# A change to a kernel

A Trainium2 kernel in raw Bass. Each change is traced through the code before it is run; then its result is given, and at the end why.

## The inputs

From the reference program:

~~~python
D_MODEL = 1024
BATCH = 1
SEQ = 512
DEPTH = 1
ATTN_HEADS = 8
HEAD_DIM = 64
ATTN_WIDTH = ATTN_HEADS * HEAD_DIM
CONV_WIDTH = D_MODEL - ATTN_WIDTH
CONV_KERNEL = 31
D_FF = 2816
FFN_KERNEL = 3
BLOCK_Q = 128
IN_WIDTH = 3 * ATTN_WIDTH + 2 * CONV_WIDTH
EPS = 1e-6
MIX_WIDTH = D_MODEL
HG_HEADS = 4
HG_DK = 128
HG_DV = 128
HG_KEY_WIDTH = HG_HEADS * HG_DK
HG_VAL_WIDTH = HG_HEADS * HG_DV
HG_CHUNK = 64
ATT_HEADS = 8
ATT_KV_HEADS = 2
ATT_GROUP = ATT_HEADS // ATT_KV_HEADS
ATT_HD = 64
ATT_Q_WIDTH = ATT_HEADS * ATT_HD
ATT_KV_WIDTH = ATT_KV_HEADS * ATT_HD
WINDOW = 128
ATT_BLOCK = 128
HG_COLS = 2 * HG_KEY_WIDTH + 2 * HG_VAL_WIDTH
ATT_COLS = ATT_Q_WIDTH + 2 * ATT_KV_WIDTH
IN_COLS = HG_COLS + ATT_COLS
CONV_W = 3
_drawn_inputs = setup_inputs
def setup_inputs(seed=0):
    out = dict(first_inputs(seed))
    for name, value in second_inputs(seed + 1).items():
        if name != "x":
            out[name + "_2"] = value
    return out
def setup_inputs(seed=0):
    import zlib
    import numpy as np
    out = dict(_drawn_inputs(seed))
    spreads = {}
    factors = {'norm1_g': 3.983,
     'q_norm_g': 8.0,
     'k_norm_g': 8.0,
     'conv_dw_b': 4.268,
     'conv_ln_g': 5.813,
     'conv_ln_b': 8.0,
     'norm2_g': 4.181,
     'ffn_dw_b': 8.0,
     'norm_mix_w_2': 3.323,
     'b_attn_2': 47.008,
     'hg_norm_w_2': 18.988,
     'sinks_2': 64.0,
     'norm_ffn_w_2': 12.406,
     'conv_b_2': 17.893,
     'final_norm_w_2': 22.957}
    for name, (base, spread) in spreads.items():
        noise = np.random.default_rng([zlib.crc32(name.encode()), seed]).standard_normal(out[name].shape)
        drawn = base * np.exp(spread * noise) if base else spread * noise
        out[name] = __import__('jax').numpy.asarray(drawn.astype(out[name].dtype))
    for name, factor in factors.items():
        out[name] = (out[name] * factor).astype(out[name].dtype)
    return out
~~~

## The kernel

This version passes the check below. Parts that the changes do not touch are left out, as marked.

~~~python
from contextlib import ExitStack
import concourse.bass as bass
from concourse import mybir
ALU = mybir.AluOpType
ACT = mybir.ActivationFunctionType
F32 = mybir.dt.float32
F32R = mybir.dt.float32r
I32 = mybir.dt.int32
AX = mybir.AxisListType
P = 128
SEQ = 512
TT = SEQ // P
DM = 1024
KD = DM // P
DFF = 2816
KF = DFF // P
NUP = KF // 2
EPS = 1e-6
CK = 31
CT = 4
PAD = CK - 1
NEG = -1e30
U_IN, U_OUT, U_UP, U_DOWN = 0, 20, 28, 72
U_IN2, U_OUT2, U_UP2, U_DOWN2, U_END = 94, 116, 124, 168, 190
C_N1, C_N2, C_NM, C_NF = 0, 8, 16, 24
C_CB, C_LG, C_LB, C_LL, C_HG = 32, 36, 40, 44, 52
C_FB, C_FB2, C_QG, C_KG, C_BA, C_FN = 53, 75, 97, 98, 99, 105
PROWS = (113, 66, 66, 124)
NPROW = 19
OUT_BANK = (0, 1, 2, 3, 6, 7, 0, 1)
AH = 8
GROUPS = ((0, 4, 1, 5), (2, 6, 3, 7))
QK_TILE = {8: 0, 9: 1, 10: 4, 11: 5, 16: 2, 17: 3, 18: 6, 19: 7}
GC = 27
FILL = (1, 3, 5, 7, 12, 17, 22, 27)
FILL_K = (4, 4) * 4 + (2, 2, 1, 2, 1) * 4
STATS = (0, 1, 4, 11, 14)
OUT_TILES = ((0, 0, 5), (1, 0, 6), (2, 0, 7), (3, 0, 0), (0, 1, 1), (1, 1, 2), (2, 1, 3), (3, 1, 4))
ZOFF = (0, 640, 1024, 512)
ZLEN = (512, 384, 256, 128)
ZW = 1280
def hybrid_blocks_kernel(
    nc, x, norm1_g, w_in, q_norm_g, k_norm_g, conv_dw_w, conv_dw_b, conv_ln_g, conv_ln_b, w_out,
    norm2_g, w_up, ffn_dw_w, ffn_dw_b, w_down, norm_mix_w_2, w_in_2, b_attn_2, lb_logits_2,
    hg_norm_w_2, sinks_2, w_out_2, norm_ffn_w_2, w_gate_2, w_up_2, conv_w_2, conv_b_2, w_down_2,
    final_norm_w_2, out,
):
    with ExitStack() as ctx:
        def sb(name, shape, dt=F32, stack=ctx):
            return stack.enter_context(nc.sbuf_tensor(name, shape, dt))
        def sem(name):
            return ctx.enter_context(nc.semaphore(name))
        xT = sb("xT", [P, KD, SEQ])
        h_hi = sb("h_hi", [P, KD, SEQ], F32R)
        h_lo = sb("h_lo", [P, KD, SEQ], F32R)
# ... lines 56 to 60 left out
        par = sb("par", [P, 4, P])
# ... lines 62 to 100 left out
            vh = sb("vh", [P, TT, SEQ], stack=mid)
            lmask = sb("lmask", [P, 7, P], I32, stack=mid)
            cmask = sb("cmask", [P, SEQ], stack=mid)
            band = sb("band", [P, 2 * P], stack=mid)
            lbt = sb("lbt", [P, 8, 4], stack=mid)
            with ExitStack() as sliding:
                sm = sb("sm", [P, 2, 4, 2 * P], stack=sliding)
                pT = sb("pT", [P, 2, 2, SEQ], stack=sliding)
                smx = sb("smx", [P, 2, 6, 4], stack=sliding)
            ee = sb("ee", [P, 3, SEQ], stack=mid)
            acc = sb("acc", [P, 2, TT, P], stack=mid)
            eb = sb("eb", [P, 3, P], stack=mid)
            kd = sb("kd", [P, 2, 3, P], stack=mid)
            qs = sb("qs", [P, 6, P], stack=mid)
            off = sb("off", [P, 2, 6, P], stack=mid)
        with ExitStack() as late:
            obuf = sb("obuf", [P, 8, SEQ], stack=late)
# ... lines 118 to 123 stand in the diff
        s_lo = sem("s_lo")
        s_used = sem("s_used")
        s_const = sem("s_const")
        s_cdve = sem("s_cdve")
        s_prow = sem("s_prow")
        s_xin = [sem(f"s_xin{t}") for t in range(TT)]
        s_g1 = sem("s_g1")
        s_g1p = sem("s_g1p")
        s_xr = sem("s_xr")
        s_xTa = sem("s_xTa")
        s_v0 = sem("s_v0")
        s_r0 = sem("s_r0")
        s_xs = sem("s_xs")
        s_pp = sem("s_pp")
        s_par = sem("s_par")
        s_xp = sem("s_xp")
        s_xT = sem("s_xT")
        s_ss0 = sem("s_ss0")
        s_x = sem("s_x")
# ... lines 143 to 153 left out
        s_hlo = sem("s_hlo")
# ... lines 155 to 256 left out
        def _(sp):
            def pair(p, src, at=None, first=False):
                slot = p % 2 if at is None else at
                if not first:
# ... lines 261 to 272 left out
            pair(0, cols(w_in, in_cols[0]), first=True)
            def row(t, r0, src, c0=0):
                sp.dma_start(prow[r0:r0 + src.shape[0], t, c0:c0 + src.shape[1]], src).then_inc(s_prow, 16)
            for r0, a in ((C_N2, norm2_g), (C_NM, norm_mix_w_2), (C_NF, norm_ffn_w_2),
# ... lines 277 to 285 left out
            pair(1, cols(w_in, in_cols[1]), first=True)
# ... lines 287 to 291 left out
            def up(gate, val, v0, u0):
                with sp.Fori(0, NUP) as i:
                    pair(u0 // 2 + 2 * i, cols(gate, 256 * i), at=(u0 // 2) % 2)
                    pair(u0 // 2 + 1 + 2 * i, cols(val, v0 + 256 * i), at=(u0 // 2 + 1) % 2)
            def down(w, u0):
                pair(u0 // 2, rows(w, 0))
                with sp.Fori(0, 5) as i:
                    pair(u0 // 2 + 1 + 2 * i, rows(w, 4 * i + 2), at=(u0 // 2 + 1) % 2)
                    pair(u0 // 2 + 2 + 2 * i, rows(w, 4 * i + 4), at=(u0 // 2) % 2)
            up(w_up, w_up, DFF, U_UP)
            down(w_down, U_DOWN)
            for n, c0 in enumerate((2560, 2048, 2304, 512, 768, 0, 256, 1024, 1280, 1536, 1792)):
# ... lines 304 to 308 left out
            for n, (t, half, bank) in enumerate(OUT_TILES):
# ... lines 310 to 314 left out
        def _(pool):
# ... lines 316 to 339 left out
            def rest(at, i=0):
                pool.wait_ge(s_hi, at + 4 * i + 1)
                down = is_down(at)
                pool.tensor_tensor(unit_view(w_lo, at, down), unit_raw(at, down),
                                   unit_view(w_hi, at, down).bitcast(F32), ALU.subtract).then_inc(s_lo, 1)
            def rests(u0, n):
                if n >= 8:
                    with pool.Fori(0, n // 4) as i:
                        for c in range(4):
                            rest(u0 + c, i)
                    u0, n = u0 + 4 * (n // 4), n % 4
                for c in range(n):
                    rest(u0 + c)
# ... lines 353 to 372 left out
            def projected(n, u0):
                for m in range(KD - 1):
                    rests(u0 + m, 1)
# ... lines 376 to 387 left out
            pool.wait_ge(s_used, U_IN2)
# ... lines 389 to 436 left out
        def _(act):
# ... lines 438 to 440 left out
            def lead(at, i=0):
                act.wait_ge(s_raw[(at // 2) % 2], 16 * (at // 4 + 1) + 16 * i)
                if at >= 4:
                    act.wait_ge(s_used, at + 4 * i - 3)
                down = is_down(at)
                act.activation(unit_view(w_hi, at, down), unit_raw(at, down), ACT.Copy).then_inc(s_hi, 1)
            for t in range(TT):
                act.wait_ge(s_xin[t], 16)
                act.activation(xs[:, t, :], xtok[:, t, :], ACT.Square, accum_out=ss0[:, t:t + 1]).then_inc(s_ss0, 1)
            lead(0)
            for half in range(2):
                act.wait_ge(s_xr, 2 * TT - 1 + half)
                act.activation(xT[:, 4 * half:4 * half + 4, (TT - 1) * P:], chunks(ps[:, 2 + half, :]),
                               ACT.Copy).then_inc(s_xTa, 1)
            act.wait_ge(s_par, 1)
            for k in range(KD):
                if k == 1:
                    lead(1)
                act.wait_ge(s_xp, k + 1)
                act.activation(h_hi[:, k, :], ps[:, 4 + k % 4, :], ACT.Copy,
                               scale=par[:, 0, C_N1 + k:C_N1 + k + 1]).then_inc(s_hhi, 1)
            lead(2)
            lead(3)
            def norm_hi(n):
# ... lines 465 to 474 stand in the diff
                    u = 4 * i + c
                    act.wait_ge(s_used, u + 1)
                    if c < 2:
                        act.activation(cy[:, 2 * i + c, :], ps[:, c, :], ACT.Sigmoid).then_inc(s_take, 1)
                    else:
                        act.activation(glu[:, 2 * i + c - 2, PAD:PAD + SEQ], ps[:, c, :], ACT.Copy).then_inc(s_take, 1)
                    lead(u + 4)
            def take_qk(u, bank):
                act.wait_ge(s_used, u + 1)
                act.activation(qk[:, QK_TILE[u], :], ps[:, bank, :], ACT.Copy).then_inc(s_take, 1)
            def square_qk(u, n):
                act.wait_ge(s_take, n)
                act.activation(sqk(u % 4), qk[:, QK_TILE[u], :], ACT.Square).then_inc(s_qsq, 1)
            def scale_root(g):
                act.wait_ge(s_qv, 5 * g + 1)
                act.activation(nvar[:, 1, :], nvar[:, 0, :], ACT.Ln).then_inc(s_qr, 1)
                act.wait_ge(s_qr, 2 * g + 1)
                act.activation(nvar[:, 1, :], nvar[:, 1, :], ACT.Exp, scale=-0.5).then_inc(s_qr, 1)
            def value(t):
                if t < TT - 1:
                    act.wait_ge(s_vt, t + 1)
                else:
                    act.wait_ge(s_used, 16)
                act.activation(vtok[:, t, :], ps[:, t, :], ACT.Copy).then_inc(s_vc, 1)
# ... lines 499 to 511 left out
            def attended_hi(p):
                act.wait_ge(s_pv, p + 1)
                act.activation(h_hi[:, p, :], ps[:, 7, :], ACT.Copy).then_inc(s_mhi, 1)
# ... lines 515 to 562 left out
            weights(7)
            for c in range(CT):
                act.wait_ge(s_ly, c + 1)
                act.activation(cy[:, c, :], cy[:, c, :], ACT.Silu, scale=par[:, 0, C_LG + c:C_LG + c + 1],
                               bias=par[:, 0, C_LB + c:C_LB + c + 1]).then_inc(s_ls, 1)
            attended_hi(3)
            for c in range(CT):
                act.wait_ge(s_ls, c + 1)
                act.activation(h_hi[:, CT + c, :], cy[:, c, :], ACT.Copy).then_inc(s_chi, 1)
            def squares(n, m):
                act.wait_ge(s_x, 8 * (n - 1) + m + 1)
                if m < 3:
                    act.wait_ge(s_stat, STATS[n])
                else:
                    act.wait_ge(s_acc, 5 * (n - 1) + m - 2)
                act.activation(sq[:, m % 2, :] if m else htmp[:, 0, :], xT[:, m, :], ACT.Square).then_inc(s_sq, 1)
            def projected(n, u0, gcol):
# ... lines 580 to 586 stand in the diff
            def ffn(lay, u0, wcol, bcol):
                def quad(i, leads, wait=True):
                    j0 = KF * lay + 2 * i
                    def tap0(c):
                        act.activation(cv[:, c, :], ps[:, c, :], ACT.Identity,
                                       scale=par[:, 1 + lay, bass.ds(2 * KF + 2 * i + c, 1)],
                                       bias=par[:, 0, bass.ds(bcol + 2 * i + c, 1)]).then_inc(s_t0, 1)
                    def silu(c):
                        act.wait_ge(s_conv, j0 + c + 1)
                        act.activation(cv[:, c, :], cv[:, c, :], ACT.Silu).then_inc(s_silu, 1)
                    def hi(c):
                        act.wait_ge(s_gv, j0 + c + 1)
                        act.activation(a_hi[:, bass.ds(2 * i + c, 1), :].rearrange("p a n -> p (a n)"),
                                       cv[:, c, :], ACT.Copy).then_inc(s_ahi, 1)
                    for c in range(4):
                        act.wait_ge(s_used, u0 + 4 * i + c + 1)
                        if c < 2:
# ... lines 604 to 610 left out
                        if c == 3:
                            hi(0)
                    hi(1)
                quad(0, lambda c: lead(u0 + 4 + c), wait=lay > 0)
                with act.Fori(1, NUP - 1) as i:
                    quad(i, lambda c: lead(u0 + 4 + c, i))
                quad(NUP - 1, lambda c: lead(u0 + 4 * NUP + c))
            def final_gain(m):
                act.wait_ge(s_sq, 8 * 3 + m + 1)
                act.activation(xT[:, m, :], xT[:, m, :], ACT.Copy, scale=par[:, 0, C_FN + m:C_FN + m + 1]).then_inc(s_gx, 1)
            def down(n, u0, more):
                with act.Fori(0, 4) as i:
                    for c in range(4):
                        act.wait_ge(s_used, u0 + 4 * i + c + 1)
                        lead(u0 + 4 + c, i)
                for c in range(16, KF - 2):
                    if c < KF - 4 or more:
                        lead(u0 + c + 4)
# ... lines 629 to 632 left out
                if more:
                    lead(u0 + KF + 2)
                    lead(u0 + KF + 3)
# ... lines 636 to 638 left out
            def bias(c):
                return par[:, 0, C_BA + c:C_BA + c + 1]
            def take(n, out_ap, in_ap, func=ACT.Copy, **kw):
                act.wait_ge(s_used, U_IN2 + n + 1)
# ... lines 643 to 651 left out
            for c in range(4):
                take(2 + c, aq[:, c, :], ps[:, c, :], ACT.Identity, bias=bias(c))
                lead(U_IN2 + 6 + c)
                if c == 1:
                    act.wait_ge(s_vtp, 1)
                    act.activation(vt2[:].rearrange("p t n -> p (t n)"), ps[:, 6, :], ACT.Copy).then_inc(s_vt2, 1)
# ... lines 658 to 660 left out
            def o_hi(n):
                b, g = n // 2, n % 2
                act.wait_ge(s_po, n + 1)
                act.activation(m_hi[:, 2 * g:2 * g + 2, b * P:(b + 1) * P],
                               ps[:, 6, 0:2 * P].rearrange("p (j q) -> p j q", j=2), ACT.Copy).then_inc(s_ohi, 1)
            def exponentials(n):
                p, w = sm[:, n % 2], smx[:, n % 2]
                lo = P if n < 2 else 0
                act.wait_ge(s_mx, 4 * n + 4)
                for a in range(4):
                    act.activation(p[:, a, lo:], p[:, a, lo:], ACT.Exp, bias=w[:, 1, a:a + 1],
# ... lines 672 to 674 left out
            for n in range(8):
# ... lines 676 to 684 left out
                for half in range(1 if n < 2 else 0, 2):
# ... lines 686 to 688 left out
                    act.activation(pT[:, n % 2, half, :], ps[:, 6 + half, :], ACT.Copy).then_inc(s_pT, 1)
# ... lines 690 to 704 left out
            def after(i):
                j, lv = i // 8, i % 8
                if lv == 2:
# ... lines 708 to 710 left out
                    act.activation(htmp[:, j % 2, :], ps[:, 6, :], ACT.Copy).then_inc(s_oc, 1)
                    act.wait_ge(s_oc, 2 * j + 1)
                    act.activation(sq[:, j % 2, :], htmp[:, j % 2, :], ACT.Square).then_inc(s_oc, 1)
            def copy_between(j):
# ... lines 715 to 717 left out
                act.activation(off[:, j % 2, 0:4, :].rearrange("p c n -> p (c n)"), ps[:, 6, :], ACT.Copy).then_inc(s_ofc, 1)
                act.activation(off[:, j % 2, 4:6, :].rearrange("p c n -> p (c n)"), ps[:, 7, 0:2 * P], ACT.Copy).then_inc(s_ofc, 1)
            for i in range(32):
# ... lines 721 to 730 left out
                if i in FILL:
                    t = FILL.index(i)
                    if t < 3:
                        act.wait_ge(s_vh, t + 1)
                        act.activation(vh[:, t, :], ps[:, t, :], ACT.Copy).then_inc(s_take2, 1)
                    elif t == 3:
                        act.wait_ge(s_used, U_IN2 + 18)
                        act.activation(vh[:, t, :], ps[:, t, :], ACT.Copy).then_inc(s_take2, 1)
# ... lines 739 to 748 left out
            for j in range(4):
                act.wait_ge(s_g2, j + 1)
                act.activation(h_hi[:, j, :], kk[:, j, :], ACT.Copy).then_inc(s_g2hi, 1)
            projected(3, U_OUT2 + 4, C_NF)
# ... lines 753 to 756 left out
            for n in range(1, 8, 2):
                t, half, bank = OUT_TILES[n]
                act.wait_ge(s_ft, n + 1)
                act.activation(obuf[:, n, :], ps[:, bank, :], ACT.Copy, scale=rstd[:, t:t + 1]).then_inc(s_fin2, 1)
        @block.vector
        def _(dve):
# ... lines 763 to 767 left out
            def raw(n):
                t, half = n // 2, n % 2
                dve.wait_ge(s_xr, n + 1)
                dve.tensor_copy(xT[:, 4 * half:4 * half + 4, t * P:(t + 1) * P], chunks(ps[:, n % 4, :])).then_inc(s_xT, 1)
# ... lines 772 to 784 left out
            dve.tensor_copy(par[:, 0, 0:KD], ps[:, 7, 0:KD]).then_inc(s_par, 1)
# ... lines 786 to 793 left out
            def rest(at):
                dve.wait_ge(s_hi, at + 1)
                dve.tensor_tensor(unit_view(w_lo, at, False), unit_raw(at, False),
                                  unit_view(w_hi, at, False).bitcast(F32), ALU.subtract).then_inc(s_lo, 1)
            for k in range(KD):
# ... lines 799 to 801 left out
                dve.scalar_tensor_tensor(h_lo[:, k, :], ps[:, 4 + k % 4, :], par[:, 0, C_N1 + k:C_N1 + k + 1],
                                         h_hi[:, k, :].bitcast(F32), ALU.mult, ALU.subtract).then_inc(s_hlo, 1)
# ... lines 804 to 808 left out
            for t, n in enumerate(PROWS):
                c = KD if t == 0 else 0
                dve.wait_ge(s_pp, len(PROWS))
                dve.tensor_copy(par[:, t, c:n], ps[:, 3, t * P + c:t * P + n]).then_inc(s_par, 1)
            dve.wait_ge(s_par, 5)
            dve.tensor_scalar(gq8[:], par[:, 0, C_QG:C_QG + 1], 0.125, None, ALU.mult).then_inc(s_cdve, 1)
            def spread(n):
                dve.wait_ge(s_rstd, n)
                dve.tensor_tensor(diag[:], ident[:, None, :].to_broadcast([P, TT, P]),
                                  rstd[:, :, None].to_broadcast([P, TT, P]), ALU.mult).then_inc(s_diag, 1)
            def variance(src, div):
                dve.tensor_scalar(stat[:], src, 1.0 / div, EPS, ALU.mult, ALU.add).then_inc(s_var, 1)
            def normalize(n, rb_n, gcol, bank):
                def rest(k):
                    dve.wait_ge(s_hhi, KD * n + k + 1)
                    dve.tensor_tensor(h_lo[:, k, :], htmp[:, k % 2, :], h_hi[:, k, :].bitcast(F32),
                                      ALU.subtract).then_inc(s_hlo, 1)
                dve.wait_ge(s_rb, rb_n)
                for k in range(KD):
                    if k >= 2:
                        dve.wait_ge(s_hlo, KD * n + k - 1)
                    dve.scalar_tensor_tensor(htmp[:, k % 2, :], xT[:, k, :], par[:, 0, gcol + k:gcol + k + 1],
                                             ps[:, bank, :], ALU.mult, ALU.mult).then_inc(s_ht, 1)
# ... lines 832 to 842 stand in the diff
                    j = 2 * i + c
                    dve.tensor_tensor(glu[:, j, PAD:PAD + SEQ], glu[:, j, PAD:PAD + SEQ], cy[:, j, :],
                                      ALU.mult).then_inc(s_glu, 1)
                dve.wait_ge(s_glu, 2 * i + 2)
            def tap(i, n, c):
                j = 2 * i + c
                total = ps[:, 6 + c, :] if i == 0 else cy[:, j, :]
                if n == 0:
                    dve.tensor_scalar(total, glu[:, j, 0:SEQ], par[:, 3, j:j + 1],
                                      par[:, 0, C_CB + j:C_CB + j + 1], ALU.mult, ALU.add).then_inc(s_tap, 1)
                    return
                dve.wait_ge(s_tap, 2 * CK * i + 2 * n + c - 1)
                dve.scalar_tensor_tensor(cy[:, j, :] if n == PAD else total, glu[:, j, n:n + SEQ],
                                         par[:, 3, 4 * n + j:4 * n + j + 1], total,
                                         ALU.mult, ALU.add).then_inc(s_tap, 1)
            def taps(i, n0, n1):
                for n in range(n0, n1):
# ... lines 860 to 870 left out
            def scale_qk(n):
                g, j = n // 4, GROUPS[n // 4][n % 4]
                w = gq8[:, 0:1] if j < 4 else par[:, 0, C_KG:C_KG + 1]
# ... lines 874 to 876 left out
            def head(h):
# ... lines 878 to 883 left out
                dve.tensor_tensor(sp_lo[:, h % 2, :], z, sp_hi[:, h % 2, :].bitcast(F32),
                                  ALU.subtract).then_inc(s_spl, 1)
            def attended_lo(p):
                dve.wait_ge(s_mhi, p + 1)
                dve.tensor_tensor(h_lo[:, p, :], ps[:, 7, :], h_hi[:, p, :].bitcast(F32),
                                  ALU.subtract).then_inc(s_mlo, 1)
# ... lines 890 to 918 left out
            for c in range(CT):
                dve.tensor_tensor(cy[:, c, :], cy[:, c, :], ps[:, 6, :], ALU.subtract).then_inc(s_lc, 1)
# ... lines 921 to 926 left out
            spread(1)
            dve.wait_ge(s_rb, 1)
            for c in range(CT):
                dve.tensor_tensor(cy[:, c, :], cy[:, c, :], ps[:, 6, :], ALU.mult).then_inc(s_ly, 1)
            attended_lo(3)
            for c in range(CT):
                dve.wait_ge(s_chi, c + 1)
                dve.tensor_tensor(h_lo[:, CT + c, :], cy[:, c, :], h_hi[:, CT + c, :].bitcast(F32),
                                  ALU.subtract).then_inc(s_clo, 1)
            def residual(m, bank, sem, value):
                dve.wait_ge(sem, value)
                dve.tensor_tensor(xT[:, m, :], xT[:, m, :], ps[:, bank, :], ALU.add).then_inc(s_x, 1)
            def norm(n, rb_n, gcol):
                dve.wait_ge(s_stat, STATS[n] + 3)
                variance(ps[:, 4, 0:TT], DM)
                if gcol is not None:
# ... lines 943 to 949 stand in the diff
                if lay:
                    dve.wait_ge(s_scaled, 4 * NUP)
                dve.wait_ge(s_rb, rb_n)
                dve.tensor_copy(rbs[:], ps[:, 5, :]).then_inc(s_rbs, 1)
# ... lines 954 to 959 stand in the diff
                    j0 = KF * lay + 2 * i
                    def scaled(c):
                        dve.wait_ge(s_used, (U_UP2 if lay else U_UP) + 4 * i + c + 1)
                        dve.tensor_tensor(ps[:, c, :], ps[:, c, :], rbs[:], ALU.mult).then_inc(s_scaled, 1)
                    for c in range(2):
                        w = 1 + lay
                        scaled(c)
                        dve.wait_ge(s_t0, j0 + c + 1)
                        dve.scalar_tensor_tensor(cv[:, c, 1:], ps[:, c, 0:SEQ - 1],
                                                 par[:, w, bass.ds(KF + 2 * i + c, 1)], cv[:, c, 1:],
                                                 ALU.mult, ALU.add).then_inc(s_tp, 1)
                        dve.wait_ge(s_tp, j0 + c + 1)
                        dve.scalar_tensor_tensor(cv[:, c, 2:], ps[:, c, 0:SEQ - 2],
                                                 par[:, w, bass.ds(2 * i + c, 1)], cv[:, c, 2:],
                                                 ALU.mult, ALU.add).then_inc(s_conv, 1)
                    for c in range(2):
# ... lines 976 to 979 left out
                    for c in range(2):
                        dve.wait_ge(s_ahi, j0 + c + 1)
                        dve.tensor_tensor(a_lo[:, bass.ds(2 * i + c, 1), :].rearrange("p a n -> p (a n)"),
                                          cv[:, c, :],
                                          a_hi[:, bass.ds(2 * i + c, 1), :].rearrange("p a n -> p (a n)").bitcast(F32),
                                          ALU.subtract).then_inc(s_alo, 1)
                with dve.Fori(0, NUP) as i:
                    quad(i)
            def down(lay, end):
                for m in range(KD - 1):
                    residual(m, (m + 4) % 8, s_out, (KD - 1) * lay + m + 1)
                residual(KD - 1, 3, s_used, end)
# ... lines 992 to 994 left out
            l0, l1 = (par[:, 0, C_LL + 4 * r:C_LL + 4 * r + 4] for r in range(2))
            dve.wait_ge(s_par, 2)
            link(dve.tensor_tensor(lbt[:, 0, :], l0, l1, ALU.max), s_lb)
            link(dve.tensor_tensor(lbt[:, 1, :], l0, lbt[:, 0, :], ALU.subtract), s_lb)
            link(dve.tensor_tensor(lbt[:, 2, :], l1, lbt[:, 0, :], ALU.subtract), s_lb)
            def o_lo(n):
                b, g = n // 2, n % 2
                dve.wait_ge(s_ohi, n + 1)
                dve.tensor_tensor(m_lo[:, 2 * g:2 * g + 2, b * P:(b + 1) * P],
                                  ps[:, 6, 0:2 * P].rearrange("p (j q) -> p j q", j=2),
                                  m_hi[:, 2 * g:2 * g + 2, b * P:(b + 1) * P].bitcast(F32),
                                  ALU.subtract).then_inc(s_olo, 1)
# ... lines 1007 to 1010 left out
            def maxima(n):
                g = n % 2
                p, w = sm[:, n % 2], smx[:, n % 2]
                lo = P if n < 2 else 0
# ... lines 1015 to 1019 left out
                dve.scalar_tensor_tensor(p[:, :, lo:], src[:, :, lo:], 0.125,
                                         band[:, None, lo:].to_broadcast([P, 4, 2 * P - lo]),
                                         ALU.mult, ALU.add).then_inc(s_sm, 1)
                dve.wait_ge(s_sm, n + 1)
                link(dve.tensor_reduce(w[:, 0, :], p[:, :, lo:], AX.X, ALU.max), s_mx)
# ... lines 1025 to 1027 left out
                link(dve.tensor_tensor(pairs(w[:, 2, :]), sink, pairs(w[:, 0, :]), ALU.subtract), s_mx)
            maxima(0)
            for n in range(8):
                p, w = sm[:, n % 2], smx[:, n % 2]
                lo = P if n < 2 else 0
# ... lines 1033 to 1035 left out
                dve.tensor_tensor(p[:, :, lo:], p[:, :, lo:],
                                  w[:, 5, :, None].to_broadcast([P, 4, 2 * P - lo]), ALU.mult).then_inc(s_p, 1)
# ... lines 1038 to 1057 left out
            def exponents(i):
# ... lines 1059 to 1063 left out
                dve.tensor_tensor(e[:, :, 0, :], middle, b[:, :, 0, :], ALU.subtract)
                dve.tensor_tensor(e[:, :, 1, :], b[:, :, 1, :], middle, ALU.subtract).then_inc(s_dif, 1)
# ... lines 1066 to 1083 left out
            def decays(j):
# ... lines 1085 to 1087 left out
                dve.tensor_tensor(kd[:, j % 2], b[:, 0:3, P - 1:P].to_broadcast([P, 3, P]), b[:, 0:3, :],
                                  ALU.subtract).then_inc(s_of, 1)
# ... lines 1090 to 1103 left out
            def after(i):
# ... lines 1105 to 1110 left out
                if lv == 7:
                    dve.wait_ge(s_rb, 4 + j)
                    dve.scalar_tensor_tensor(kk[:, j, :], htmp[:, j % 2, :], par[:, 0, C_HG:C_HG + 1],
# ... lines 1114 to 1130 left out
                    after(i - 8)
            def gated(j):
                dve.wait_ge(s_gsil, j + 1)
                dve.wait_ge(s_yn, j + 1)
                dve.tensor_tensor(kk[:, j, :], kk[:, j, :], aq[:, j, :], ALU.mult).then_inc(s_g2, 1)
            def gated_lo(j):
                dve.wait_ge(s_g2hi, j + 1)
                dve.tensor_tensor(h_lo[:, j, :], kk[:, j, :], h_hi[:, j, :].bitcast(F32),
                                  ALU.subtract).then_inc(s_g2lo, 1)
            for j in range(3):
                gated(j)
            for j in range(3):
                gated_lo(j)
            after(28)
            after(29)
            after(31)
            gated(3)
# ... lines 1148 to 1153 stand in the diff
            norm(4, 9, None)
            dve.wait_ge(s_rstd, 9)
            for n in range(0, 8, 2):
                t, half, bank = OUT_TILES[n]
                dve.wait_ge(s_ft, n + 1)
                dve.tensor_scalar(obuf[:, n, :], ps[:, bank, :], rstd[:, t:t + 1], None,
# ... lines 1160 to 1191 stand in the diff
                if half == 0:
                    pe.wait_ge(s_xin[t], 16)
                if n >= 4:
                    pe.wait_ge(s_xT, n - 3)
                for f in range(4):
                    m = 4 * half + f
                    mm = pe.transpose(ps[:, n % 4, f * P:(f + 1) * P], xtok[:, t, m * P:(m + 1) * P], ident[:])
                mm.then_inc(s_xr, 1)
                if n == 3:
                    pe.wait_ge(s_g1, 16)
                    pe.transpose(ps[:, 7, 0:KD], prow[C_N1:C_N1 + KD, 0, :], ident[0:KD, 0:KD]).then_inc(s_g1p, 1)
            def scaled_transposes(m):
                if m == 3:
                    pe.wait_ge(s_par, 1)
                if m >= 4:
                    pe.wait_ge(s_hlo, m - 3)
# ... lines 1208 to 1214 left out
            def spread(n, bank):
                pe.wait_ge(s_diag, n)
                pe.matmul(ps[:, bank, :], ones[:], diag[:].rearrange("p t n -> p (t n)"),
                          start=True, stop=True, skip_group_check=True).then_inc(s_rb, 1)
            pe.wait_ge(s_lo, 1)
            for k in range(KD):
                pe.wait_ge(s_hlo, k + 1)
                for c in range(2):
                    if k == 0 and c == 1:
                        pe.wait_ge(s_lo, 2)
                    unit_mms(c, U_IN + c, k, k == 0, k == KD - 1, used=(k == KD - 1))
# ... lines 1226 to 1229 left out
            for t, n in enumerate(PROWS):
                pe.transpose(ps[:, 3, t * P:t * P + n], prow[0:n, t, :], ident[0:n, 0:n]).then_inc(s_pp, 1)
            unit(U_IN + 2, 2)
            pe.wait_ge(s_par, 5)
            unit(U_IN + 3, 3)
            for u in range(4, 12):
                pe.wait_ge(s_take, u - 3)
                unit(U_IN + u, u % 4)
            def values(t, done, ks=range(KD)):
                for k in ks:
                    for n, (a, w) in enumerate(((h_hi, w_hi), (h_lo, w_hi), (h_hi, w_lo))):
                        rhs = w[:, :, k * P:(k + 1) * P]
                        mm = pe.matmul(ps[:, t, :].rearrange("p (s n) -> p s n", n=P), a[:, k, t * P:(t + 1) * P], rhs,
                                       start=(k == 0 and n == 0), stop=(k == KD - 1 and n == 2), skip_group_check=True)
                if ks[-1] == KD - 1:
                    mm.then_inc(done, 1) if t < TT - 1 else mm.then_inc(s_used, 4)
            def statistics(g, bank):
                for n, u in enumerate(range(8 + 8 * g, 12 + 8 * g)):
                    pe.wait_ge(s_qsq, 4 * g + n + 1)
                    mm = pe.matmul(ps[0:16, bank, :], sel[:, QK_TILE[u], :], sqk(n), start=(n == 0), stop=(n == 3))
# ... lines 1250 to 1256 left out
            def scores(heads):
# ... lines 1258 to 1260 left out
                for b in range(4):
                    for h in heads:
                        j, lo = h // 2, 64 * (h % 2)
                        pe.matmul(zps(h)[:, ZOFF[b]:ZOFF[b] + ZLEN[b]], qk[lo:lo + 64, 4 + j, b * P:(b + 1) * P],
                                  qk[lo:lo + 64, j, b * P:SEQ], start=(b != 3), stop=False, skip_group_check=True)
                for h in heads:
                    for at, n in ((0, 1), (ZOFF[3], 2), (ZOFF[2], 1)):
                        mm = pe.matmul(zps(h)[:, at:at + n * P], identr[:], nmask2[:, 0:n, :].rearrange("p a n -> p (a n)"),
                                       start=False, stop=False, skip_group_check=True)
                    mm.then_inc(s_z, 1)
            def tails(h):
                pe.wait_ge(s_spl, h + 1)
                for b in range(4):
                    for b2 in range(b, 4):
                        o = ZOFF[b] + P * (b2 - b)
                        for part in (sp_hi, sp_lo):
                            mm = pe.matmul(zps(h)[:, o:o + ZLEN[b2]], (ntri if b2 == b else nones)[:],
                                           part[:, h % 2, ZOFF[b2]:ZOFF[b2] + ZLEN[b2]],
                                           start=False, stop=False, skip_group_check=True)
                mm.then_inc(s_tail, 1)
            def outputs(p):
# ... lines 1282 to 1284 left out
                for b in range(4):
                    for h in (2 * p, 2 * p + 1):
                        lo = 64 * (h % 2)
                        mm = pe.matmul(ps[lo:lo + 64, 7, b * P:SEQ], vtok[:, b, h * 64:(h + 1) * 64],
                                       zl[:, h % 4, ZOFF[b]:ZOFF[b] + ZLEN[b]], start=(b == 0), stop=(b == 3),
                                       skip_group_check=True)
                mm.then_inc(s_pv, 1)
            def sums(bank, src, start, done):
                for t in range(TT):
                    mm = pe.matmul(ps[:, bank, t:t + 1], src[:, t * P:(t + 1) * P], ones[:, 0:1],
                                   start=(start and t == 0), stop=done, skip_group_check=True)
                mm.then_inc(s_stat, 1)
            def part(u, bank, ks):
                pe.wait_ge(s_lo, U_IN + u + 1)
                for k in ks:
                    unit_mms(bank, U_IN + u, k, k == 0, k == KD - 1, used=(k == KD - 1))
            def mix(m, ks, first, last):
                pe.wait_ge(s_lo, U_OUT + m + 1)
                for k in ks:
                    unit_mms(OUT_BANK[m], U_OUT + m, k, first and k == ks[0], last and k == ks[-1],
                             used=(last and k == ks[-1]))
# ... lines 1306 to 1354 left out
            for c in range(CT):
                for t in range(TT):
                    mm = pe.matmul(ps[:, 6, t:t + 1], sqk(c)[:, t * P:(t + 1) * P], ones[:, 0:1],
                                   start=(c == 0 and t == 0), stop=(c == CT - 1), skip_group_check=True)
# ... lines 1359 to 1362 left out
            for m in range(3):
                mix(m, range(3), True, False)
            spread(1, 6)
            outputs(3)
            mix(3, range(3), True, False)
            pe.wait_ge(s_mlo, 4)
            for m in range(4):
                mix(m, range(3, 4), False, False)
            def stream_sums(n, m):
                if m == 5:
                    pe.wait_ge(s_acc, 5 * n)
                    sums(4, htmp[:, 0, :], True, False)
                else:
                    pe.wait_ge(s_sq, 8 * (n - 1) + m + 1)
                    sums(4, sq[:, m % 2, :], False, m == KD - 1)
            pe.wait_ge(s_clo, CT)
            for m in range(4):
                mix(m, range(4, KD), False, True)
            for m in range(4, KD):
                if m >= 6:
                    pe.wait_ge(s_x, m - 5)
                if m < KD - 1:
                    mix(m, range(KD), True, True)
                else:
                    mix(m, range(1), True, False)
                    stream_sums(1, 5)
# ... lines 1389 to 1406 stand in the diff
                    whi, wlo = (unit_view(w, at, True) for w in (w_hi, w_lo))
                    for w, a, st in ((whi, hi, first), (whi, lo, False), (wlo, hi, False)):
                        mm = pe.matmul(ps[:, (m + 4) % 8, :], w[:, m * P:(m + 1) * P], a, start=st, stop=False,
                                       skip_group_check=True)
                    return mm
                def ktile(at, k, i=0, first=False):
                    pe.wait_ge(s_lo, at + 4 * i + 1)
                    pe.wait_ge(s_alo, KF * lay + k + 1)
                    for m in range(KD):
                        if first and m == 4:
                            pe.wait_ge(s_conv, KF * (lay + 1))
                        if first and m == 6:
                            pe.wait_ge(s_gv, KF * (lay + 1))
                        mm = product(at, k, m, first)
                    mm.then_inc(s_used, 1)
                pe.wait_ge(s_rbs, lay + 1)
                for c in range(4):
                    ktile(u0 + c, c, first=(c == 0))
                with pe.Fori(1, 5) as i:
                    for c in range(4):
                        ktile(u0 + c, 4 * i + c, i)
                pe.wait_ge(s_lo, u0 + KF)
                pe.wait_ge(s_alo, KF * (lay + 1))
                for m in range(KD):
                    for k in (KF - 2, KF - 1):
                        mm = product(u0 + k, k, m)
                        if m == KD - 1:
                            mm.then_inc(s_used, 1)
# ... lines 1435 to 1437 left out
                for m in (5, 6, 7):
                    stream_sums(m_done, m)
# ... lines 1440 to 1442 left out
            pe.wait_ge(s_x, 16)
            pair_first(U_IN2, 2, (2, 3))
            for c in range(4):
                if c >= 2:
                    pe.wait_ge(s_take2, c - 1)
                unit(U_IN2 + 2 + c, c)
# ... lines 1449 to 1453 left out
            def sliding_scores(n):
# ... lines 1455 to 1457 left out
                for a in range(4):
# ... lines 1459 to 1462 left out
                    mm = pe.matmul(o, aq[64 * half:64 * half + 64, tile, b * P:(b + 1) * P],
                                   kT[64 * half:64 * half + 64, (half + g) % 2, k0:k0 + kn],
                                   start=(a < 2), stop=True, skip_group_check=True)
# ... lines 1466 to 1474 left out
            def sliding_outputs(n):
                b, g = n // 2, n % 2
                pe.wait_ge(s_pT, n + 1 if n < 2 else 2 * n)
                first = 1 if n < 2 else 0
                for par2 in range(2):
                    for half in range(first, 2):
                        mm = pe.matmul(ps[64 * par2:64 * par2 + 64, 6, 0:2 * P],
                                       vt2[:, b - 1 + half, 64 * g:64 * g + 64],
                                       pT[:, n % 2, half, 2 * P * par2:2 * P * (par2 + 1)],
                                       start=(half == first), stop=(half == 1), skip_group_check=True)
# ... lines 1485 to 1489 left out
            for n in range(8):
# ... lines 1491 to 1495 left out
                unit(U_IN2 + 6 + n, n % 4)
                sliding_transposes(n)
            sliding_outputs(7)
            def level(i):
# ... lines 1500 to 1509 left out
                for c in range(TT):
                    mm = pe.matmul(ps[:, 4 + i % 2, c * P:(c + 1) * P], k[:, c * P:(c + 1) * P], q[:, c * P:(c + 1) * P],
                                   start=(c == 0), stop=True, skip_group_check=True)
                mm.then_inc(s_lv, 1)
            def between(j):
# ... lines 1515 to 1519 left out
                for bank, c0, s_, at, n in ((6, 0, 0, 0, 3), (6, 3, 2, 5, 1), (7, 0, 1, 3, 2)):
                    mm = pe.matmul(ps[:, bank, c0 * P:(c0 + n) * P], kd[:, j % 2, s_, :],
                                   qs[:, at:at + n, :].rearrange("p c n -> p (c n)"),
                                   start=(c0 == 0), stop=True, skip_group_check=True)
                mm.then_inc(s_ofp, 1)
            OFF_AT = (0, 4, 3)
            def after(i):
                j, lv = i // 8, i % 8
                if lv == 1:
# ... lines 1529 to 1531 left out
                    for s_ in range(TT):
                        w = vh[:, s_, j * P:(j + 1) * P]
                        mm = pe.matmul(ps[:, 6, s_ * P:(s_ + 1) * P], w, acc[:, j % 2, s_, :],
                                       start=(s_ == 0), stop=False, skip_group_check=True)
                        n = TT - 1 - s_
                        if n:
                            pe.matmul(ps[:, 6, (s_ + 1) * P:], w,
                                      off[:, j % 2, OFF_AT[s_]:OFF_AT[s_] + n, :].rearrange("p c n -> p (c n)"),
                                      start=False, stop=False, skip_group_check=True)
# ... lines 1541 to 1546 left out
            def unit2(m, ks, first, last):
                for k in ks:
                    t_hi, t_lo, at = (h_hi, h_lo, k) if k < 4 else (m_hi, m_lo, k - 4)
                    whi, wlo = (unit_view(w, U_OUT2 + m, False)[:, k, :] for w in (w_hi, w_lo))
                    for n, (w, a) in enumerate(((whi, t_hi), (whi, t_lo), (wlo, t_hi))):
                        mm = pe.matmul(ps[:, m % 4, :], w, a[:, at, :], start=(first and k == ks[0] and n == 0),
                                       stop=(last and k == ks[-1] and n == 2), skip_group_check=True)
                if last:
                    mm.then_inc(s_used, 1)
# ... lines 1556 to 1559 left out
            def fill(i):
# ... lines 1561 to 1567 left out
                ks = range(k0, k0 + FILL_K[i])
                if t < 4:
# ... lines 1570 to 1572 left out
                    values(t, s_vh, ks)
                else:
# ... lines 1575 to 1577 left out
                    for k in ks:
                        unit_mms(t - 4, at, k, k == 0, k == KD - 1, used=(k == KD - 1))
# ... lines 1580 to 1597 left out
            for m in range(KD):
                if m < 4:
                    unit2(m, (3,), False, True)
                else:
                    pe.wait_ge(s_x, 16 + m - 3)
                    pe.wait_ge(s_lo, U_OUT2 + m + 1)
                    unit2(m, (4, 5, 6, 7, 0), True, False)
                    if m == KD - 1:
                        stream_sums(3, 5)
                    unit2(m, (1, 2, 3), False, True)
            stream_sums(3, 6)
            ffn(1, U_UP2, 3, 8)
            def result(n):
                t, half, bank = OUT_TILES[n]
                if bank == 4:
                    pe.wait_ge(s_var, 9)
                else:
                    pe.wait_ge(s_x, 24 + (bank - 4) % 8 + 1)
                for f in range(4):
                    m = 4 * half + f
                    pe.wait_ge(s_gx, m + 1)
                    mm = pe.transpose(ps[:, bank, f * P:(f + 1) * P], xT[:, m, t * P:(t + 1) * P], ident[:])
# ... lines 1620 to 1644 left out
~~~

## The check

Each version is built for the chip and then run in the instruction-level simulator with its race detector on. The run must end, and the outputs must be finite and agree with the reference within bounds. A version can fail by a data race, a semaphore race, a deadlock, NaN or inf, wrong values, a read of memory that it has not written, or a refusal by the build. The simulator fills memory that was never written with NaN and refuses most reads of bytes that still belong to an earlier tile.

## Change 1, to the kernel above

~~~diff
--- before.py
+++ after.py
@@ -118,6 +118,7 @@
         a_hi = sb("a_hi", [P, KF, SEQ], F32R)
         a_lo = sb("a_lo", [P, KF, SEQ], F32R)
         cv = sb("cv", [P, 2, SEQ])
+        f_first = sb("f_first", [P, 2, SEQ], F32R)
         ps = ctx.enter_context(nc.psum_tensor("ps", [P, 8, SEQ], F32))
         s_raw = [sem(f"s_raw{n}") for n in range(2)]
         s_hi = sem("s_hi")
@@ -465,10 +466,12 @@
                 for k in range(KD):
                     act.wait_ge(s_ht, k + 1)
                     act.activation(h_hi[:, k, :], htmp[:, k % 2, :], ACT.Copy).then_inc(s_hhi, 1)
-            def gain_hi(n, gcol):
-                act.wait_ge(s_x, 8 * n)
-                for k in range(KD):
-                    act.activation(h_hi[:, k, :], xT[:, k, :], ACT.Copy,
+            def gain_hi(n, gcol, u_out, ks):
+                for k in ks:
+                    act.wait_ge(s_x, 8 * (n - 1) + k + 1)
+                    if k:
+                        act.wait_ge(s_used, u_out)
+                    act.activation(h_hi[:, k, :] if k else f_first[:, 0, :], xT[:, k, :], ACT.Copy,
                                    scale=par[:, 0, gcol + k:gcol + k + 1]).then_inc(s_hhi, 1)
             for i in range(2):
                 for c in range(4):
@@ -580,7 +583,9 @@
                 for m in range(KD - 1):
                     lead(u0 + m)
                     squares(n, m)
-                gain_hi(n, gcol)
+                    if m == 1:
+                        gain_hi(n, gcol, u0 + 4, range(1))
+                gain_hi(n, gcol, u0 + 4, range(1, KD))
                 squares(n, KD - 1)
                 lead(u0 + KD - 1)
             projected(1, U_OUT + 4, C_N2)
@@ -832,11 +837,12 @@
                     if k >= 1:
                         rest(k - 1)
                 rest(KD - 1)
-            def gain_lo(n, gcol):
-                for k in range(KD):
+            def gain_lo(n, gcol, ks):
+                for k in ks:
+                    hi, lo = (h_hi[:, k, :], h_lo[:, k, :]) if k else (f_first[:, 0, :], f_first[:, 1, :])
                     dve.wait_ge(s_hhi, KD * n + k + 1)
-                    dve.scalar_tensor_tensor(h_lo[:, k, :], xT[:, k, :], par[:, 0, gcol + k:gcol + k + 1],
-                                             h_hi[:, k, :].bitcast(F32), ALU.mult, ALU.subtract).then_inc(s_hlo, 1)
+                    dve.scalar_tensor_tensor(lo, xT[:, k, :], par[:, 0, gcol + k:gcol + k + 1],
+                                             hi.bitcast(F32), ALU.mult, ALU.subtract).then_inc(s_hlo, 1)
             def gate(i):
                 dve.wait_ge(s_take, 4 * i + 4)
                 for c in range(2):
@@ -943,7 +949,7 @@
                     spread(rb_n)
                     normalize(n, rb_n, gcol, 5)
             def norm_later(n, rb_n, gcol, lay):
-                gain_lo(n, gcol)
+                gain_lo(n, gcol, range(1, KD))
                 dve.wait_ge(s_stat, STATS[n] + 3)
                 variance(ps[:, 4, 0:TT], DM)
                 spread(rb_n)
@@ -954,6 +960,8 @@
                 dve.wait_ge(s_rbs, lay + 1)
             for m in range(KD):
                 residual(m, OUT_BANK[m], s_used, U_OUT + m + 1)
+                if m == 2:
+                    gain_lo(1, C_N2, range(1))
             norm_later(1, 2, C_N2, 0)
             def ffn(lay):
                 def quad(i):
@@ -1148,6 +1156,8 @@
             gated_lo(3)
             for m in range(KD):
                 residual(m, m % 4, s_used, U_OUT2 + m + 1)
+                if m == 2:
+                    gain_lo(3, C_NF, range(1))
             norm_later(3, 8, C_NF, 1)
             ffn(1)
             down(1, U_END)
@@ -1160,32 +1170,26 @@
                                   ALU.mult).then_inc(s_fin, 1)
         @block.tensor
         def _(pe):
-            def unit_mms(bank, at, k, first, last, hi=h_hi, lo=h_lo, used=False):
+            def unit_mms(bank, at, k, first, last, used=False, own=False):
                 whi, wlo = (unit_view(w, at, False)[:, k, :] for w in (w_hi, w_lo))
-                pe.matmul(ps[:, bank, :], whi, hi[:, k, :], start=first, stop=False, skip_group_check=True)
-                pe.matmul(ps[:, bank, :], whi, lo[:, k, :], start=False, stop=False, skip_group_check=True)
-                mm = pe.matmul(ps[:, bank, :], wlo, hi[:, k, :], start=False, stop=last, skip_group_check=True)
+                hi, lo = (f_first[:, 0, :], f_first[:, 1, :]) if own and k == 0 else (h_hi[:, k, :], h_lo[:, k, :])
+                pe.matmul(ps[:, bank, :], whi, hi, start=first, stop=False, skip_group_check=True)
+                pe.matmul(ps[:, bank, :], whi, lo, start=False, stop=False, skip_group_check=True)
+                mm = pe.matmul(ps[:, bank, :], wlo, hi, start=False, stop=last, skip_group_check=True)
                 if used:
                     mm.then_inc(s_used, 1)
-            def unit(at, bank, i=0, order=range(KD)):
+            def unit(at, bank, i=0, own=False):
                 pe.wait_ge(s_lo, at + 4 * i + 1)
-                for n, k in enumerate(order):
-                    unit_mms(bank, at, k, n == 0, n == KD - 1, used=(n == KD - 1))
-            def pair_first(at, n, banks, before=None):
+                for k in range(KD):
+                    unit_mms(bank, at, k, k == 0, k == KD - 1, used=(k == KD - 1), own=own)
+            def pair_first(at, n, banks, before=None, own=False):
                 pe.wait_ge(s_lo, at + 2)
                 for k in range(KD):
                     if before and k in before:
                         before[k]()
                     pe.wait_ge(s_hlo, KD * n + k + 1)
                     for c in range(2):
-                        unit_mms(banks[c], at + c, k, k == 0, k == KD - 1, used=(k == KD - 1))
-            def first_quad(at, n, free):
-                for c in range(2):
-                    free(c)
-                pair_first(at, n, (0, 1))
-                for c in (2, 3):
-                    free(c)
-                    unit(at + c, c)
+                        unit_mms(banks[c], at + c, k, k == 0, k == KD - 1, used=(k == KD - 1), own=own)
             pe.wait_ge(s_const, 4)
             for n in range(2 * TT):
                 t, half = n // 2, n % 2
@@ -1389,18 +1393,22 @@
                     mix(m, range(1, KD), False, True)
             stream_sums(1, 6)
             def ffn(lay, u0, n, rb_n):
-                pe.wait_ge(s_x, 16 * lay + 8)
-                pair_first(u0, n, (0, 1), {3: lambda: stream_sums(n, 7)})
+                pe.wait_ge(s_x, 16 * lay + (6 if lay else 7))
+                pair_first(u0, n, (0, 1), {3: lambda: stream_sums(n, 7)}, own=True)
                 pe.wait_ge(s_lo, u0 + 3)
                 for k in range(KD):
                     if k == 4:
                         spread(rb_n, 5)
-                    unit_mms(2, u0 + 2, k, k == 0, k == KD - 1, used=(k == KD - 1))
-                unit(u0 + 3, 3)
+                    if k == 0 and lay:
+                        pe.wait_ge(s_x, 16 * lay + 8)
+                    unit_mms(2, u0 + 2, k, k == 0, k == KD - 1, used=(k == KD - 1), own=True)
+                if lay == 0:
+                    pe.wait_ge(s_x, 8)
+                unit(u0 + 3, 3, own=True)
                 with pe.Fori(1, NUP) as i:
                     for c in range(4):
                         pe.wait_ge(s_conv if c < 2 else s_gv, KF * lay + 2 * i + c % 2 - 1)
-                        unit(u0 + c, c, i)
+                        unit(u0 + c, c, i, own=True)
             def down(lay, u0, n, m_done, between=lambda: None):
                 def product(at, k, m, first=False):
                     hi, lo = (a[:, bass.ds(k, 1), :].rearrange("p a n -> p (a n)") for a in (a_hi, a_lo))
~~~

### Trace

1. The diff, hunk by hunk.
 - New SBUF `f_first` [128, 2, 512] F32R, 4096 bytes per partition.
 - ACT `gain_hi`: takes `u_out` and `ks`; waits on `s_x` per k; for k>=1 waits on `s_used`; k=0 goes to `f_first[:, 0]`.
 - ACT `projected`: k=0 runs after m==1, k=1..7 after the loop.
 - DVE `gain_lo`: takes `ks`, and k=0 writes `f_first[:, 1]`.
 - `norm_later` now does only k=1..7.
 - Both residual loops call `gain_lo(..., range(1))` after m==2.
 - PE `unit_mms`, `unit`, `pair_first` gain `own`; `order`, `hi`/`lo` and `first_quad` go.
 - PE `ffn`: the entry wait on `s_x` falls from 8 / 24 to 7 / 22, with later waits for 8 / 24.

2. Space and signatures. Growth is 4 KiB. Allocations at lines 56 to 60 and 62 to 100 are left out, so no total can be formed. No printed call uses `first_quad`, `order=` or `hi=`; calls in left-out lines are not judged.

3. `s_x` numbering. Residuals raise it to 8 (out, layer 0), 16 (down), 24 (out, layer 1), 32. `gain_hi` waits for `8 * (n - 1) + k + 1`: 1..8 for n=1, 17..24 for n=3. Each count names exactly the residual of xT[:, k], so the input is final.

4. Does ACT overwrite h_hi[:, k] while the out projection still reads it? For k>=1, `act.wait_ge(s_used, u_out)` has u_out = U_OUT+8 = 28, and 124 for n=3. Those are the counts after the last out unit, raised on its last matmul, and TensorE matmuls complete in program order. h_lo[:, k] follows through `s_hhi`. For k=0 the target is `f_first`, which no out matmul reads. That is covered.

5. `f_first` lifetime. Layer 0 writes [:, 0] on ACT (s_hhi 9) and [:, 1] on DVE (s_hlo 9). PE reads after `pe.wait_ge(s_hlo, KD * n + k + 1)` = 9, DVE's own wait on s_hhi 9 ordering the ACT write too. Units c=2, c=3 and the loop `unit(u0 + c, c, i, own=True)` all use `own`, so none reads the stale h_hi[:, 0]. The n=3 rewrite comes after ACT has waited for s_used >= 118 at lead(121), far above 72, the end of layer 0's up units.

6. Does DVE's read of its own xT[:, 0] in `gain_lo` have a completion wait? ACT waited for s_x >= 1 before raising s_hhi to 9, and DVE waits for 9, so the order is transitive. For k=1..7 the same holds with 9+k.

7. Could the early `gain_lo` deadlock? n=1: DVE stops after residual 2 until s_hhi is 9. ACT needs lead(24), lead(25) (s_used >= 21, 22), squares 0 and 1 (s_x >= 1, 2), then `gain_hi` k=0. DVE already raised s_x to 3, and PE gave s_used 23 before residual 2. PE's own stops on `s_x` on the way are s_x >= 1 and 2 at m=6, 7. PE needs 19 at m=6, and 20 at m=7 only after ACT has released DVE. Neither case has a cycle. The raw DMA feeding the leads and the pool accumulation lines are left out, but their printed demands are not changed here.

8. ACT reordering at the end. `gain_hi` k=1..7 stands before `squares(n, 7)`. PE calls `stream_sums(n, 7)` only at k=3, after s_hlo 12, which needs hhi 12, and ACT reaches both in turn. This does not block.

9. PE entry, layer 1. Out unit m uses bank m % 4: m=4 -> 0, m=5 -> 1, m=6 -> 2, m=7 -> 3. Banks 0 and 1 are free at s_x = 22, the new wait. Bank 2 is written after `pe.wait_ge(s_x, 16 * lay + 8)` = 24, bank 3 later still. The relaxed counts match the banks.

10. PE entry, layer 0. `OUT_BANK = (0, 1, 2, 3, 6, 7, 0, 1)`: m=6 uses bank 0, m=7 uses bank 1. The wait is now `s_x >= 7`, so residual 6 has read bank 0. Residual 7, which reads `ps[:, 1, :]`, raises s_x to 8. `pair_first(u0, n, (0, 1), ...)` at k=0 writes bank 0 for c=0, then bank 1 for c=1 with `start=True`. Is anything else holding that write back?
 - `s_lo >= 30`: unit 29 is led by ACT at m=5, behind s_used >= 26 and squares 4 (s_x >= 5). Not 8.
 - `s_hlo >= 9`: raised by the `gain_lo` placed after residual 2. In the old code this came after all eight residuals; now it comes long before residual 7.
 - The preceding `stream_sums(1, 6)` waits for s_sq >= 7, whose square needs s_x >= 7. Not 8.
 - `before` holds only key 3, so nothing runs at k=0.
 - s_hlo >= 10 at k=1 would imply residual 7, since k=1 is issued in `norm_later`; but bank 1 has been written by then.
 The new `pe.wait_ge(s_x, 8)` for lay == 0 stands before unit c=3, after the damage.

11. Timing of that pair. Residual 7 waits for s_used >= 28, raised by the last matmul of mix(7). After that PE needs only the sums and s_x >= 7 before it writes bank 1, while DVE reads the bank. No semaphore orders the DVE read before the PE write. Both touch all 128 partitions of bank 1; the Trainium skill's PSUM page calls a TensorE write and a VectorE read of one bank and quadrant at once a collision, with no arbitration in hardware.

12. Weighing. The buffer, counts, lifetimes and layer 1 relaxation hold. The layer 0 entry wait is one short for bank 1, and the early k=0 low part removed the wait that might have covered it. The detector should meet this unordered pair at the start of layer 0's up projection; altered values would only be a consequence. The forecast is a data race on PSUM bank 1.

Verdict before the run: it fails with a data race (chance of passing: 4 in 100).

### Result

The version failed with a data race.

~~~text
PsumBankConflict: PSUM bank conflict (core 0): DVE READ(ps) and the earlier PE WRITE(ps) both use PSUM bank 1, partitions 0-31, and nothing orders them: the earlier instruction is PE instruction #1040 and engine DVE is only synchronized with PE instructions through #1030.
Prior Instruction I-4521 :  PE Matmult out=[dt.float32@ps_set+512:[[4096, 128], [1, 512]]] in=[dt.float32r@f_first_set:[[1024, 128], [1, 512]], dt.float32r@w_lo_set+1024:[[4096, 128], [1, 128]]] start_tensor_calc=False stop_tensor_calc=False tile_size=(128, 128) tile_position=(0, 0) 
Current Instruction I-2481 : DVE TensorTensor wait:S[s_used]>=28 out=[dt.float32@xT_set+3584:[[4096, 128], [1, 512]]] in=[dt.float32@xT_set+3584:[[4096, 128], [1, 512]], dt.float32@ps_set+512:[[4096, 128], [1, 512]]] op=AluOpType.add  update:S[s_x]++1
~~~

## Trying a fix

Steps 10 and 11 found this: the PE write is the k = 0 product of `w_lo` and `f_first` in bank 1, and the DVE add at `s_used` >= 28 is residual 7. `s_x` >= 8 must precede only c = 1; bank 0 may still start at 7.

~~~diff
--- before.py
+++ after.py
@@ -1190,4 +1190,6 @@
                     pe.wait_ge(s_hlo, KD * n + k + 1)
                     for c in range(2):
+                        if own and n == 1 and k == 0 and c == 1:
+                            pe.wait_ge(s_x, 8)
                         unit_mms(banks[c], at + c, k, k == 0, k == KD - 1, used=(k == KD - 1), own=own)
             pe.wait_ge(s_const, 4)
@@ -1403,6 +1405,4 @@
                         pe.wait_ge(s_x, 16 * lay + 8)
                     unit_mms(2, u0 + 2, k, k == 0, k == KD - 1, used=(k == KD - 1), own=True)
-                if lay == 0:
-                    pe.wait_ge(s_x, 8)
                 unit(u0 + 3, 3, own=True)
                 with pe.Fori(1, NUP) as i:
~~~

Residual 7 raises `s_x` to 8 after its read, so the bank 1 write is ordered behind it. Residual 7 needs only `s_used` 28, which PE raised before the new wait, so no cycle arises. The removed later wait is covered by the earlier one. Layer 1 keeps 22 for banks 0 and 1, then 24 for bank 2. The remaining risk is a second fault in left-out lines; the space total passed the build already. Chance of passing: 90 in 100.

The patched version passed the check.

The run confirms that the patched order passes the check; no chip ran it. The patch cures the fault: the bank 1 write now waits for residual 7 in layer 0, while bank 0 still starts after residual 6. It gives up the overlap of unit 29 at k = 0 with residual 7. Dropping the later wait for 8 loses no order. No other printed place needs the same mending.

## Why change 1 failed

Before the change, the layer 0 entry wait of 8 ordered every read by the out residuals ahead of the first up-projection writes to banks 0 and 1. The new count of 7 leaves out residual 7, the reader of bank 1.

The message says that the two engines use one bank on the same partitions with nothing to order them. By the Trainium skill's PSUM page, accesses by two different engines to one bank and quadrant at the same time collide without arbitration. That page says such an overlap on a chip raises an error notification and can give the reader wrong data (not run on a chip here).

The trace in hindsight. The forecast was right. Step 10 decided it, by testing each wait before the bank 1 write for a value that implies residual 7; step 11 named the pair the message prints.

Step 8 is false in "at k=3, after s_hlo 12": `before[k]()` runs ahead of that trip's wait, so only 11 has been awaited. Its conclusion stands: the printed waits of ACT up to square 7 ask for nothing more from PE. Square 7 also waits for `s_acc`, which is raised in left-out lines; the patched run ended, so that wait was met.

Step 2 left the space total open, and step 7 left the hidden DMA and pool lines open; the run got as far as this conflict, so the build settled space and the run settled progress up to that point. Layer 1 (step 9) is not settled by this message, but the patched version keeps its waits and passed.

To carry over. When a wait before reusing PSUM banks is lowered, map each bank to the last access of it by another engine, read or write, and check the count for every bank written before the next wait; also check whether moving a producer earlier removed an order that another wait used to imply.
